# A change to a kernel

A Trainium2 kernel in raw Bass. Each change is traced through the code before it is run; then its result is given, and at the end why.

## The inputs

From the reference program:

~~~python
D_MODEL = 2048
BATCH = 1
SEQ = 512
DEPTH = 1
GRID_W = 64
NA_HEADS = 16
NA_HEAD_DIM = 64
NA_WIDTH = NA_HEADS * NA_HEAD_DIM
NA_WIN_ROWS = 8
NA_WIN_COLS = 16
NA_QBLOCK_COLS = 16
NA_KBLOCK_COLS = NA_QBLOCK_COLS + NA_WIN_COLS
ML_HEADS = 4
ML_HEAD_DIM = 256
ML_WIDTH = ML_HEADS * ML_HEAD_DIM
ML_CHUNK = 128
CONV_WIDTH = 3
D_FF = 5504
LN_EPS = 1e-5
NEG_BIG = -1e30
DEEPNORM_ALPHA = (2 * DEPTH) ** 0.25
DEEPNORM_BETA = (8 * DEPTH) ** -0.25
IN_SIZES = (3 * NA_WIDTH, ML_WIDTH, ML_WIDTH, ML_WIDTH, ML_WIDTH, 4 * ML_HEADS, 2 * D_MODEL)
IN_WIDTH = sum(IN_SIZES)
IN_SPLIT_POINTS = tuple(int(v) for v in np.cumsum(IN_SIZES)[:-1])
kernel_name = "hybrid_natten_mlstm_convglu_deepnorm"
_drawn_inputs = setup_inputs
def setup_inputs(seed: int = 0) -> dict:
    key = jax.random.key(seed)
    ks = jax.random.split(key, 20)
    f32 = jnp.float32
    nrm = lambda k, shape, sc: jax.random.normal(k, shape, f32) * sc
    L = DEPTH
    return {
        "x": nrm(ks[0], (BATCH, SEQ, D_MODEL), 1.0),
        "w_in": nrm(ks[1], (L, D_MODEL, IN_WIDTH), D_MODEL ** -0.5),
        "na_rpb": nrm(ks[2], (L, NA_HEADS, 2 * NA_WIN_ROWS - 1, 2 * NA_WIN_COLS - 1), 0.1),
        "ml_conv_w": nrm(ks[3], (L, CONV_WIDTH, 2 * ML_WIDTH), CONV_WIDTH ** -0.5),
        "ml_conv_b": nrm(ks[4], (L, 2 * ML_WIDTH), 0.02),
        "ml_igate_b": nrm(ks[5], (L, 2 * ML_HEADS), 0.1),
        "ml_fgate_b": jnp.linspace(3.0, 6.0, 2 * ML_HEADS, dtype=f32)[None, :] + nrm(ks[6], (L, 2 * ML_HEADS), 0.1),
        "ml_norm_w": 1.0 + nrm(ks[7], (L, ML_WIDTH), 0.1),
        "w_branch_na": nrm(ks[8], (L, NA_WIDTH, D_MODEL), NA_WIDTH ** -0.5),
        "w_branch_ml": nrm(ks[9], (L, ML_WIDTH, D_MODEL), ML_WIDTH ** -0.5),
        "w_out": nrm(ks[10], (L, D_MODEL, D_MODEL), D_MODEL ** -0.5 * DEEPNORM_BETA),
        "ln1_g": 1.0 + nrm(ks[11], (L, D_MODEL), 0.1),
        "ln1_b": nrm(ks[12], (L, D_MODEL), 0.02),
        "ffn_w_up": nrm(ks[13], (L, D_MODEL, 2 * D_FF), D_MODEL ** -0.5),
        "ffn_conv_w": nrm(ks[14], (L, CONV_WIDTH, D_FF), CONV_WIDTH ** -0.5),
        "ffn_conv_b": nrm(ks[15], (L, D_FF), 0.02),
        "ffn_w_down": nrm(ks[16], (L, D_FF, D_MODEL), D_FF ** -0.5 * DEEPNORM_BETA),
        "ln2_g": 1.0 + nrm(ks[17], (L, D_MODEL), 0.1),
        "ln2_b": nrm(ks[18], (L, D_MODEL), 0.02),
    }
def setup_inputs(seed=0):
    import zlib
    import numpy as np
    out = dict(_drawn_inputs(seed))
    spreads = {}
    factors = {'na_rpb': 8.0,
     'ml_conv_b': 8.0,
     'ml_igate_b': 46.005,
     'ml_norm_w': 3.755,
     'ln1_b': 2.775,
     'ffn_conv_b': 8.0,
     'ln2_b': 2.856}
    for name, (base, spread) in spreads.items():
        noise = np.random.default_rng([zlib.crc32(name.encode()), seed]).standard_normal(out[name].shape)
        drawn = base * np.exp(spread * noise) if base else spread * noise
        out[name] = __import__('jax').numpy.asarray(drawn.astype(out[name].dtype))
    for name, factor in factors.items():
        out[name] = (out[name] * factor).astype(out[name].dtype)
    return out
~~~

## The kernel

This version passes the check below. Parts that the changes do not touch are left out, as marked.

~~~python
import math
import numpy as np
import concourse.bass as bass
from concourse import mybir
from contextlib import ExitStack
F32 = mybir.dt.float32
F32R = mybir.dt.float32r
ACT = mybir.ActivationFunctionType
ALU = mybir.AluOpType
AX = mybir.AxisListType
P = 128
S = 512
D = 2048
KB = D // P
TT = S // P
GRID_W = 64
ROWS = S // GRID_W
# ... lines 18 to 20 left out
STRIP = 8
NJ = GRID_W // QCOLS
KSTART = [min(max(QCOLS * j - WIN_COLS // 2, 0), GRID_W - KCOLS) for j in range(NJ)]
NA_W = 1024
NA_H = 16
ML_W = 1024
ML_H = 4
DFF = 5504
# ... lines 29 to 32 left out
RPB_R, RPB_C = 15, 31
RPB_HEAD = RPB_R * RPB_C
TABLE = 7 * RPB_C + KCOLS + WIN_COLS
PAD = 16
# ... lines 37 to 42 left out
C_MLQ, C_MLK, C_MLV, C_MLO = (3 * NA_W + n * ML_W for n in range(4))
# ... lines 44 to 53 stand in the diff
OPS = (2, 3, 4, 0, 5, 6, 1)
# ... lines 55 to 58 left out
W_STEPS = 2 * W_GROUPS
W_PIECES = ((0, 2), (2, 2))
# ... lines 61 to 66 left out
N_W = 14 * W_STEPS
N_UP = N_W + 7 * FB
# ... lines 69 to 71 left out
N_LEFT = 6
BIAS_DMAS = 2
N_STEPS = 2 * NGROUP
PIECES = ((0, 2), (2, 2), (4, 1))
# ... lines 76 to 78 left out
def regions(held, spare, steps):
    out = []
    for step in range(steps):
        out.append(held)
        q11, q12, q22, q21 = held
        held, spare = (spare, q11, q21, q22), q12
    return out
REGIONS = regions((2, 3, 0, 1), 4, N_STEPS)
W_REGIONS = regions((0, 1, 2, 3), 4, W_STEPS)
# ... lines 88 to 93 left out
PAR_MLW, PAR_MLB, PAR_NW, PAR_G1, PAR_B1 = 0, 48, 64, 72, 88
PAR_FW, PAR_FB = 128, 128 + 3 * FB
PAR_OFF = (0, PAR_FW, PAR_FW + 2 * FB)
FWD_AT = (0, 4, 7, 9)
BWD_AT = (0, 1, 3, 6)
def do(hooks, u):
    for step in hooks.get(u, ()):
# ... lines 101 to 107 left out
def build(nc, x, w_in, na_rpb, ml_conv_w, ml_conv_b, ml_igate_b, ml_fgate_b, ml_norm_w, w_bna, w_bml,
          w_out, ln1_g, ln1_b, w_up, ffn_conv_w, ffn_conv_b, w_down, ln2_g, ln2_b, consts, out):
    ctx = ExitStack()
    with ctx:
        K = 1024
        ARENA = 16640
        def sb(name, shape, offset, dt=F32):
            return nc.alloc_sbuf_tensor_at(name, shape, dt, offset=ARENA + int(offset))
# ... lines 116 to 121 left out
        x_free = sb("x_free", [P, 2, KB, S], 32 * K)
        xt_hi, xt_lo, x_f32 = x_hl[:, 0, :, :], x_hl[:, 1, :, :], x_hl[:, :, :, :].bitcast(F32)
# ... lines 124 to 151 left out
        kt_lo = sb("kt_lo", [P, 2, S], 164 * K, F32R)
# ... lines 153 to 159 stand in the diff
        cv = sb("cv", [P, 2, S], 193 * K)
# ... lines 161 to 173 left out
        gw_tiles = [sb(f"gw{n}", [P, 2, 8, P], at * K, F32R) for n, at in enumerate((16, 24, 160))]
# ... lines 175 to 185 left out
        uw = sb("uw", [P, 3, 2, 8, P], 0, F32R)
        aop = sb("aop", [P, 7, 8, 2, 256], 32 * K, F32R)
        hs = [sb(f"hs{n}", [P, 8, 256], at * K) for n, at in enumerate((24, 160, 8))]
        quad = [[sb(f"quad{n}{q}", [P, 8, P], (at + 4 * q) * K) for q in range(4)] for n, at in enumerate((144, 168))]
# ... lines 190 to 214 left out
        par = sb("par", [P, 3 * P], 202 * K + 512)
# ... lines 216 to 226 left out
        rpb_pad = nc.dram_tensor("rpb_pad", [PAD + NA_H * RPB_HEAD + PAD], F32)
        rdram = nc.dram_tensor("rdram", [ML_H, 2 * S], F32)
# ... lines 229 to 239 stand in the diff
            kb, t = ((k + 8, 0), (k + 8, 1), (k, 0))[o]
            return x_hl[:, :, kb, t * 256:(t + 1) * 256]
        def y_part(j):
            return y_raw[j // 2][:, 2 * (j % 2):2 * (j % 2) + 2, :]
# ... lines 244 to 273 left out
            return step, rest // 2, rest % 2
# ... lines 275 to 283 stand in the diff
                return left_b[:, cols].rearrange("p (b c) -> p b c", b=2), 6
# ... lines 285 to 289 left out
        def uses(step, r):
            return sum(r in held for held in REGIONS[:step + 1])
# ... lines 292 to 304 left out
        ps = ctx.enter_context(nc.psum_tensor("ps", [P, 8, 512], F32))
        x_in = [sem(f"x_in{n}") for n in range(len(X_PIECES))]
        weights_in = [sem(f"weights_in{i}") for i in range(RAW)]
        quad_in = [[sem(f"quad_in{n}{q}") for q in range(4)] for n in range(2)]
        w_quad_in = [sem(f"w_quad_in{n}") for n in range(5)]
        t1_in = [sem(f"t1_in{n}") for n in range(2)]
# ... lines 311 to 313 left out
        w_hi_ready, w_lo_ready, unit_used = sem("w_hi_ready"), sem("w_lo_ready"), sem("unit_used")
# ... lines 315 to 326 left out
        g_out = (s["ident_in"], x_in[0])
        g_in, y_in = (s["wg_in"], s["mask_in"]), (s["const_in"], s["rscr_out"], s["pad_out"], s["gb_in"])
        Y_FROM = (16, 16, 48, 64)
        LATER = {"y_stored": ("par_in", 176), "xs_formed": ("xt_ps", 16), "xs_hi_done": ("xt_hi_done", 16), "xs_lo_done": ("xt_lo_done", 16),
# ... lines 331 to 337 stand in the diff
            free_v bank_read na_qk_done yna_h""".split()
# ... lines 339 to 348 left out
        win = w_in[0]
        @block.sync
        def _(sp):
            def unit(src, shape, u, n, **dims):
# ... lines 353 to 356 left out
                    dst = dst.rearrange(shape, **dims)
# ... lines 358 to 369 stand in the diff
                ml_units(h)
            with sp.Fori(0, 4) as i:
                for k in range(8):
                    unit(wk[:, 4 * (k % 4):4 * (k % 4) + 4, bass.ds(i * 256 + (2 * NA_W + P * (k // 4)), P)], "p (k c) -> p k c",
                         U_NA + i * 24, k, k=4)
# ... lines 375 to 380 left out
            def gate_quadrants(step):
                for q, last_use in ((0, 4), (3, 5), (1, 6), (2, 6)):
# ... lines 383 to 390 left out
                            sp.wait_ge(s["smx_done"], 16)
# ... lines 392 to 423 stand in the diff
                for n, (row, col) in enumerate(((0, 0), (0, 1), (1, 1), (1, 0))):
                    if step == 0:
                        sp.wait_ge(s["g_used"], FROM["g_used"] + N_G)
# ... lines 427 to 446 left out
            def quadrants(step):
# ... lines 448 to 452 left out
                for q, last_use in ((0, 4), (3, 5), (1, 6), (2, 6)):
                    if step >= 2:
                        sp.wait_ge(s["op_lo"], N_W + 7 * (step - 2) + last_use + 1)
                    first = step * P + DFF * (q % 2)
# ... lines 457 to 496 left out
        def _(pool):
# ... lines 498 to 563 left out
            for i in range(1, 4):
# ... lines 565 to 567 left out
# ... lines 568 to 574 stand in the diff
                    for b in range(2):
                        pool.dma_start(x_free[:, 1, 0:4, 256 + b * P:256 + (b + 1) * P], src[b],
                                       accum_op=ALU.add).then_inc((gt1_in[1], s["r_in"])[b], 16)
                    return
                pool.dma_start(gq[step % 2][1][:, :, :], win.rearrange("(k p) c -> p k c", p=P)[:, 0:8, first:first + P],
# ... lines 580 to 586 left out
# ... lines 587 to 598 stand in the diff
                    pool.wait_ge(s["g_lo"], FROM["g_lo"] + N_G)
# ... lines 600 to 603 left out
                pool.dma_start(mg[m % 2][:, :, :], g_dram[m].rearrange("p (g s) -> p g s", g=2)).then_inc(g_in[m % 2], 16)
# ... lines 605 to 610 left out
# ... lines 611 to 617 stand in the diff
# ... lines 618 to 638 left out
            for i, o in enumerate(OPS):
                pool.wait_ge(s["op_used"], w_piece(1, i, 1) + 1)
                w_op(1, o)
# ... lines 642 to 647 stand in the diff
# ... lines 648 to 653 left out
            def add_b11(step):
                pool.wait_ge(quad_in[step % 2][1], quad_count(step))
# ... lines 656 to 719 left out
        def _(act):
# ... lines 721 to 738 left out
            def gate_copy():
                act.wait_ge(s["gate_rows"], 1)
                nc.scalar.activation(gate_parts[:, :], ps[:, 4, :], ACT.Copy).then_inc(s["wg_hi_done"], 1)
# ... lines 742 to 746 left out
            def exp_minus_m():
# ... lines 748 to 755 stand in the diff
                        c = u // 8 - 1
                        for b in range(2):
                            act.wait_ge(s["qk_done"], h * 4 + (2 * c + b + 2))
                            nc.scalar.activation((qt_hi, kt_hi)[c][:, b, :], (qt, kt)[c][:, b, :], ACT.Copy).then_inc(s["qk_hi_done"], 1)
                    if u % 8 == 7:
                        c = u // 8
                        act.wait_ge(unit_used, ub + (8 * (c + 1) + HL))
                        if c < 2:
                            for b in range(2):
# ... lines 765 to 782 stand in the diff
                    act.wait_ge(s["vtr_done"], h + 2)
                    act.wait_ge(s["pv_done"], h * 4 + 1)
                    nc.scalar.activation(vtok_hi[:, :, 0:256], ps[:, 4:6, :].rearrange("p b (t c) -> p (b t) c", t=2),
                                         ACT.Copy).then_inc(s["vtok_done"], 1)
                def decay(c):
                    if c == 0:
                        act.wait_ge(s["rmask_done"], h + 1)
# ... lines 790 to 797 left out
                def weights_hi(c):
# ... lines 799 to 801 left out
                    nc.scalar.activation(wmat_hi[:, 1, bo:bo + (c + 1) * P], wmat[:, 1, bo:bo + (c + 1) * P],
                                         ACT.Copy).then_inc(s["sw_hi_done"], 1)
                def std():
                    act.wait_ge(s["var_done"], h + 1)
                    nc.scalar.activation(rstd[:, :], veps[:, :], ACT.Sqrt).then_inc(s["std_done"], 1)
                return {1: [v_token_major, lambda: decay(0)], 2: [lambda: decay(1)], 3: [lambda: decay(2), lambda: weights_hi(0)],
# ... lines 808 to 814 stand in the diff
                for u in range(8):
                    hi(ub, u8, u + HL)
                    for b, after in enumerate((first_out, 7)):
# ... lines 818 to 824 left out
            def na_qk(i, pr, hooks):
                ub, u8 = i * 24 + U_NA, i * 3 + U_NA // 8
# ... lines 827 to 866 left out
            def gate_hi(n):
# ... lines 868 to 876 left out
                else:
# ... lines 878 to 886 stand in the diff
                nc.scalar.activation(gate_part(n, 0), src, ACT.Copy).then_inc(s["g_hi"], 1)
# ... lines 888 to 914 left out
            def gate_u3(step):
                act.wait_ge(s["g_used"], FROM["g_used"] + 7 * step + 5)
                if step >= 2:
                    act.wait_ge(g_out[step % 2], 16 * (step // 2 + 1))
                nc.scalar.activation(gate_tile(step), bank_halves(gate_bank(step, 1)), ACT.Copy).then_inc(s["g_u3"], 1)
            def gate_lows(step):
                act.wait_ge(s["g_used"], FROM["g_used"] + 7 * step + 7)
                act.wait_ge(s["g_c22"], FROM["g_c22"] + step + 1)
                nc.scalar.activation(gate_tile(step), gate_pair(step, slice(256, 512)), ACT.Copy).then_inc(s["g_low"], 1)
            def na_sigmoid(step):
                act.wait_ge(s["g_na_sum"], FROM["g_na_sum"] + step + 1)
                nc.scalar.activation(gate_tile(step), gate_tile(step), ACT.Sigmoid).then_inc(s["g_na_sg"], 1)
            def ml_sigmoid(step):
                act.wait_ge(s["g_ml_sum"], FROM["g_ml_sum"] + step + 1)
# ... lines 929 to 940 stand in the diff
# ... lines 941 to 947 left out
                    if i == 2 and step:
                        gate_lows(step - 1)
                    if n >= 2:
                        gate_hi(n)
                    if i == 3 and step:
                        na_sigmoid(step - 1)
# ... lines 954 to 968 stand in the diff
# ... lines 969 to 973 left out
                nc.scalar.activation(dst[:, :, 0, :], mb[:, 0:7, :], ACT.Copy).then_inc(s["a_hi_done"], 1)
            for n in range(len(BRANCH)):
                hi(U_MG, U_MG // 8, n + HL)
# ... lines 977 to 983 stand in the diff
                    first, size = W_PIECES[pc]
                    r = W_REGIONS[step][OPERAND[i]]
                    src = w_region[r][:, first:first + size, :]
# ... lines 987 to 1009 left out
                else:
                    step, i, pc = down_place(n)
                    first, size = PIECES[pc]
# ... lines 1013 to 1205 left out
        def _(dve):
# ... lines 1207 to 1277 left out
            clink = Chain(dve, s["link_conv"])
# ... lines 1279 to 1287 stand in the diff
                        c = u // 8 - 1
# ... lines 1289 to 1292 left out
                    if u in (7, 15):
# ... lines 1294 to 1300 stand in the diff
                            nc.vector.scalar_tensor_tensor(cv[:, b, 0:S - 1], pb[:, 1:S], par[:, bass.ds(blk + (PAR_MLW + 32), 1)],
                                                           cv[:, b, 0:S - 1], ALU.mult, ALU.add).then_inc(s["conv_b"], 1)
# ... lines 1303 to 1309 left out
            def mlstm(h):
# ... lines 1311 to 1319 left out
                def weigh(c):
                    dve.wait_ge(s["e_done"], h * 4 + (c + 1))
                    dve.wait_ge(s["qkt_done"], h * 4 + (c + 2))
                    pb = ps[:, 6 + c % 2, :]
# ... lines 1324 to 1358 left out
                    nc.vector.tensor_scalar(veps[:, :], mv[:, :, 1], EPS, None, ALU.add).then_inc(s["var_done"], 1)
                def standardise():
                    dve.wait_ge(s["std_done"], h + 1)
                    mlink(nc.vector.reciprocal(rstd[:, :], rstd[:, :]))
                    for tc in range(4):
                        ins = nc.vector.tensor_scalar(htok[:, tc, :], htok[:, tc, :], mv[:, tc, 0:1], rstd[:, tc:tc + 1],
                                                      ALU.subtract, ALU.mult)
                    ins.then_inc(s["hn_done"], 1)
# ... lines 1367 to 1374 stand in the diff
                        4: [lambda: weigh(2), lambda: weights_lo(1)], 5: [lambda: weigh(3), lambda: weights_lo(2)],
                        6: [lambda: weights_lo(3)],
                        7: [lambda: normalise(0)], 8: [lambda: normalise(1)], 9: [lambda: normalise(2)],
# ... lines 1378 to 1384 stand in the diff
            def na_units(ub, n, hooks):
                for u in range(8):
                    lo(ub, 8 * n + u + HL)
# ... lines 1388 to 1415 left out
            def qk_low(i, pr, which):
                dve.wait_ge(s["na_qk_hi"], i * 4 + (2 * pr + which + 1))
                dve.wait_ge(s["na_vt_ps"], i + 2)
                pb = by_strip(ps[:, (2, 0)[pr] + which, :])
# ... lines 1420 to 1451 left out
                nc.vector.tensor_tensor(gate_part(n, 1), src, gate_part(n, 0).bitcast(F32), ALU.subtract).then_inc(s["g_lo"], 1)
# ... lines 1453 to 1465 left out
            def gate_form(step, j):
                q11, q12, q21, q22 = [gate_quad(step, q) for q in range(4)]
# ... lines 1468 to 1482 left out
            def ml_c22(step):
                dve.wait_ge(s["g_p5"], FROM["g_p5"] + step + 1)
                dve.wait_ge(s["g_u3"], FROM["g_u3"] + step + 1)
                nc.vector.tensor_tensor(p5g, p5g, gate_tile(step), ALU.subtract).then_inc(s["g_c22"], 1)
            def ml_c12(step):
                dve.wait_ge(s["g_u2"], FROM["g_u2"] + step + 1)
                dve.wait_ge(s["g_used"], FROM["g_used"] + 7 * step + 6)
                nc.vector.tensor_tensor(u2g, bank_halves(gate_bank(step, 2)), u2g, ALU.subtract).then_inc(s["g_c12"], 1)
            def na_sum(step):
                dve.wait_ge(s["g_low"], FROM["g_low"] + step + 1)
                nc.vector.tensor_tensor(gate_tile(step), gate_tile(step), gate_pair(step, slice(0, 256)), ALU.add).then_inc(s["g_na_sum"], 1)
            def ml_sum(step):
                dve.wait_ge(s["g_c22"], FROM["g_c22"] + step + 1)
                dve.wait_ge(s["g_c12"], FROM["g_c12"] + step + 1)
                if step >= 2:
                    dve.wait_ge(g_out[step % 2], 16 * (step // 2 + 1))
                nc.vector.tensor_tensor(val_tile(step), x_free[:, 0, 0:4:2, 256:512], x_free[:, 0, 1:4:2, 256:512],
# ... lines 1500 to 1512 stand in the diff
                        ml_c22(step - 1)
                    if i == 2 and step:
                        na_sum(step - 1)
# ... lines 1516 to 1519 left out
                    if i == 1 and step:
# ... lines 1521 to 1535 stand in the diff
# ... lines 1536 to 1565 left out
            def form(step, j):
                q11, q12, q21, q22 = quad[step % 2]
                if j == 1:
                    quad_ready(step, 3)
                    dve.wait_ge(t1_in[step % 2], quad_count(step))
                    ins = nc.vector.tensor_tensor(q12[:, :, :], q12[:, :, :], q22[:, :, :], ALU.add)
                elif j == 2:
                    quad_ready(step, 0)
                    dve.wait_ge(s["t_formed"], T_W + 3 * step + 1)
                    ins = nc.vector.tensor_tensor(q11[:, :, :], q11[:, :, :], q12[:, :, :], ALU.subtract)
                else:
                    quad_ready(step, 2)
                    dve.wait_ge(s["t_formed"], T_W + 3 * step + 2)
                    ins = nc.vector.tensor_tensor(q12[:, :, :], q12[:, :, :], q21[:, :, :], ALU.add)
                ins.then_inc(s["t_formed"], 1)
            def operand_lo(n):
                dve.wait_ge(s["op_hi"], n + 1)
                if n < N_W:
                    step, i, pc = w_place(n)
                    first, size = W_PIECES[pc]
                    src, w = w_region[W_REGIONS[step][OPERAND[i]]][:, first:first + size, :], dw[:, n % 3, :, :, :]
                elif n < N_UP:
                    step, i = divmod(n - N_W, 7)
                    src, w = quad[step % 2][(0, 1, 1, 2, 0, 3, 1)[i]][:, :, :], uw[:, n % 3, :, :, :]
                elif n < N_UP + N_LEFT:
                    src, w = left_piece(n - N_UP)[0], dw[:, n % 3, :, :, :]
                else:
                    step, i, pc = down_place(n)
                    first, size = PIECES[pc]
                    src, w = region[REGIONS[step][OPERAND[i]]][:, first:first + size, :], dw[:, n % 3, :, 0:size, :]
                nc.vector.tensor_tensor(w[:, 1, :, :], src, w[:, 0, :, :].bitcast(F32), ALU.subtract).then_inc(s["op_lo"], 1)
# ... lines 1597 to 1609 left out
                nc.vector.tensor_tensor(a, a, b, op).then_inc(s["t_formed"], 1)
# ... lines 1611 to 1695 left out
# ... lines 1696 to 1703 stand in the diff
# ... lines 1704 to 1709 left out
                nc.vector.scalar_tensor_tensor(nmu[:, :], mv[:, :, 0], -1.0, rstd[:, :], ALU.mult, ALU.mult).then_inc(ready, 1)
# ... lines 1711 to 1728 left out
            for k in range(8):
# ... lines 1730 to 1732 left out
                if k == 6:
# ... lines 1734 to 1740 stand in the diff
                dve.wait_ge(s["op_used"], N_W + 7 * step + 6)
# ... lines 1742 to 1862 left out
                nc.vector.tensor_tensor(a, a, b, op).then_inc(s["t_formed"], 1)
# ... lines 1864 to 1962 left out
        def _(pe):
# ... lines 1964 to 1972 left out
            def two_by_two(ub, k, ko, bank, act_hi, act_lo):
                unit_ready(ub, k)
                for kk in range(2):
                    for o in range(2):
                        cols = slice((2 * kk + o) * P, (2 * kk + o + 1) * P)
                        kb = 2 * ko + kk
                        last = three(ps[:, bank + o, :], whi[:, k % HL, cols], wlo[:, k % HL, cols],
                                     act_hi[:, kb, :], act_lo[:, kb, :], kb == 0, kb == KB - 1)
                last.then_inc(unit_used, 1)
# ... lines 1982 to 2025 left out
            def exponent_columns():
                pe.wait_ge(s["rows_a"], 1)
                pe.wait_ge(s["em_row"], 1)
                for d in range(2):
                    for c in range(4):
# ... lines 2031 to 2035 left out
# ... lines 2036 to 2047 stand in the diff
                    pe.wait_ge(s["free_v"], h + 2)
                    pe.wait_ge(s["y_mul"], h * 2 + 1)
                    for b in range(2):
                        for c in range(TT):
                            last = transpose(ps[:, 4 + c // 2, (c % 2) * 256 + b * P:(c % 2) * 256 + (b + 1) * P],
                                             vt[:, b, c * P:(c + 1) * P])
# ... lines 2054 to 2065 left out
                def values(tc):
# ... lines 2067 to 2072 left out
                    for d in range(2):
                        cs = list(range(tc + 1)) if d == 0 else list(range(tc, 4))
                        for c in cs:
                            slot = FWD_AT[c] + tc - c if d == 0 else BWD_AT[c] + tc
# ... lines 2077 to 2089 left out
            pe.wait_ge(s["ident_in"], 16)
# ... lines 2091 to 2103 stand in the diff
                    do(hooks, k)
# ... lines 2105 to 2110 left out
            def v_tiles(i):
# ... lines 2112 to 2114 left out
                for t in range(7):
                    first = P * t if t < 4 else ROWS * STRIP + P * (t - 4)
# ... lines 2117 to 2142 left out
            def na_values(i, pr, bank=4):
# ... lines 2144 to 2150 left out
                                      pt[:, hh, 2 * j + half, :], start=half == 0, stop=half == 1)
# ... lines 2152 to 2158 stand in the diff
                na_v(i, plus({0: [lambda: na_values(i - 1, 0)]}, attend(i - 1, 1, 1)))
# ... lines 2160 to 2166 left out
                return mm(ps[:, bank, 0:256], gw(n)[:, 1, k, :], a[:, 0, :], start=False, stop=k == 7, skip_group_check=True)
# ... lines 2168 to 2174 stand in the diff
                    if i == 0:
                        pe.wait_ge(s["g_na_sum"], FROM["g_na_sum"] + step - 1) if step >= 2 else pe.wait_ge(s["pt_done"], 15) if step \
# ... lines 2177 to 2190 left out
                    for part in range(2):
                        if part:
                            pe.wait_ge(s["g_lo"], FROM["g_lo"] + n + 1)
                        for k in range(8):
                            last = gate_block(n, k, part)
                    last.then_inc(s["g_used"], 1)
                    do(hooks, n)
            for n, (m, branch, kq) in enumerate(BRANCH):
                if kq == 0:
# ... lines 2200 to 2210 stand in the diff
                    pe.wait_ge(s["ylo_done"], 4 * branch + 2 * kq + 2)
                y_hi, y_lo = ((yml_hi, yml_lo), (yna_hi, yna_lo))[branch]
                four_by_one(U_MG, n, kq, 8, ps[:, 2 * (m % 4) + branch, :], y_hi, y_lo)
            def add_three(o, a_hi, a_lo, b_hi, b_lo, first, last):
                mm(o, a_hi, b_hi, start=first, stop=False, skip_group_check=True)
# ... lines 2216 to 2269 left out
            for step in range(FB):
                for i in range(7):
# ... lines 2272 to 2282 left out
                        pe.wait_ge(s["u2_copied"], W_STEPS + step + 1)
# ... lines 2284 to 2290 stand in the diff
                        for k in range(8):
# ... lines 2292 to 2380 left out
~~~

## The check

Each version is built for the chip and then run in the instruction-level simulator with its race detector on. The run must end, and the outputs must be finite and agree with the reference within bounds. A version can fail by a data race, a semaphore race, a deadlock, NaN or inf, wrong values, a read of memory that it has not written, or a refusal by the build. The simulator fills memory that was never written with NaN and refuses most reads of bytes that still belong to an earlier tile.

## Change 1, to the kernel above

~~~diff
--- before.py
+++ after.py
@@ -44,10 +44,17 @@
 C_GATE = 3 * NA_W + 4 * ML_W
 C_MERGE = C_GATE + 4 * ML_H
 U_ML = 0
-U_NA = U_ML + ML_H * 32
+U_NA = U_ML + ML_H * 24
 U_MG = U_NA + 4 * 24
 U_END = U_MG + KB * 4
-N_G = 7 * KB
+GS = KB + ML_H
+O_AT = 6
+N_G = 7 * GS
+def g_slot(step):
+    return KB + step - O_AT if O_AT <= step < O_AT + ML_H else step if step < O_AT else step - ML_H
+def g_first(step, right):
+    slot = g_slot(step)
+    return C_MLO + (2 * (slot - KB) + right) * P if slot >= KB else C_MERGE + D * right + slot * P
 BRANCH = [(2 * i + half, branch, kq) for i in range(KB // 2)
           for half, branch in (((0, 0), (1, 0), (0, 1), (1, 1)) if i == 0 else ((0, 0), (0, 1), (1, 0), (1, 1))) for kq in range(2)]
 LAST_UNIT = [max(n for n, (b, _, _) in enumerate(BRANCH) if b == m) for m in range(KB)]
@@ -153,7 +160,6 @@
         qt_hi = sb("qt_hi", [P, 2, S], 189 * K, F32R)
         kt_hi = sb("kt_hi", [P, 2, S], 197 * K, F32R)
         vt = sb("vt", [P, 2, S], 168 * K)
-        ot = sb("ot", [P, 2, S], 172 * K)
         rbc = sb("rbc", [P, 2, S], 181 * K)
         rmask = sb("rmask", [P, 2, S], 185 * K)
         yt = rmask
@@ -229,11 +235,13 @@
         hn_dram = nc.dram_tensor("hn_dram", [S, D], F32).ap()
         h_dram = nc.dram_tensor("h_dram", [S, D], F32).ap()
         y_dram = nc.dram_tensor("y_dram", [P, KB, S], F32).ap()
-        g_dram = nc.dram_tensor("g_dram", [KB, P, 2 * S], F32).ap()
+        g_dram = nc.dram_tensor("g_dram", [GS, P, 2 * S], F32).ap()
         m_dram = nc.dram_tensor("m_dram", [W_PAIRS * W_GROUPS, P, 7 * 512], F32).ap()
         a_dram = nc.dram_tensor("a_dram", [PAIRS * NGROUP, P, 7 * 512], F32).ap()
+        def ml_bank(h, c):
+            return 2 * ((3 * h + c) % 2)
         def gw(n):
-            return gw_tiles[0] if n == 0 else gw_tiles[2 - n % 3]
+            return gw_tiles[n if n < 2 else (n + 1) % 3]
         def x_op(o, k):
             if o >= 3:
                 return x_sum[:, o - 3, k, :, :]
@@ -275,9 +283,9 @@
         def in_pair(half):
             return mb[:, 2:8:5, :] if half == 0 else mb[:, 0:2, :]
         def quad_count(step):
-            return 16 * (8 + step // 2 + 1)
+            return 16 * (GS // 2 + step // 2 + 1)
         def region_count(step, r):
-            return 16 * (30 - r // 4 + uses(step, r))
+            return 16 * (22 + GS // 2 - r // 4 + uses(step, r))
         def left_piece(m):
             if m in (2, 5):
                 cols = slice(1024 * (m == 5), 1024 * (m == 5) + 1024)
@@ -331,7 +339,7 @@
                   "g_formed": ("wg_lo_done", 2), "g_hi": ("gate_rows", 2), "g_lo": ("cols_ps", 1), "g_used": ("par_done", 1),
                   "g_seed": ("wg_hi_done", 2), "g_p5": ("em_row", 1), "g_u2": ("exp_fx", 1), "g_u3": ("log_fx", 1),
                   "g_low": ("neg_fx", 1), "g_c22": ("rows_a", 1), "g_c12": ("cols_done", 1), "g_na_sum": ("par_ps", 1),
-                  "g_ml_sum": ("pool_set", 5), "g_na_sg": ("rmask_done", 4), "g_ml_sg": ("var_done", 4)}
+                  "g_ml_sum": ("pool_set", 5), "y_gated": ("std_done", ML_H), "g_na_sg": ("rmask_done", 4), "g_ml_sg": ("var_done", 4)}
         s.update({n: s[first] for n, (first, _) in LATER.items()})
         FROM = {n: count for n, (_, count) in LATER.items()}
         STARTS_AT_ONE = """w_done qk_done vtr_done y_mul pv_done na_vt_ps mix_done qkt_done pv_free
@@ -358,12 +366,12 @@
                 sp.dma_start(dst, src).then_inc(weights_in[n % RAW], 16)
             wk = win.rearrange("(k p) c -> p k c", p=P)
             def ml_units(h):
-                for c, col in enumerate((C_MLQ, C_MLK, C_MLV, C_MLO)):
+                for c, col in enumerate((C_MLQ, C_MLK, C_MLV)):
                     for k in range(8):
                         if isinstance(h, int) and c == 0 and k in X_FIRST:
                             sp.wait_ge(x_in[X_FIRST[k]], 16)
                         unit(wk[:, 2 * k:2 * k + 2, bass.ds(h * 256 + col, 256)], "p (k c) -> p k c",
-                             U_ML + h * 32, 8 * c + k, k=2)
+                             U_ML + h * 24, 8 * c + k, k=2)
             sp.dma_start(ident[:, :], consts[:, 0:P]).then_inc(s["ident_in"], 16)
             ml_units(0)
             with sp.Fori(1, ML_H) as h:
@@ -392,32 +400,32 @@
                     else:
                         sp.wait_ge(s["g_lo"], FROM["g_lo"] + 7 * (step - 2) + last_use + 1)
                     if (step, q) == (1, 1):
-                        src = win[0:1024, C_MERGE + D + step * P:C_MERGE + D + (step + 1) * P].rearrange("(a b p) c -> b p a c", a=4, b=2)
+                        src = win[0:1024, g_first(step, 1):g_first(step, 1) + P].rearrange("(a b p) c -> b p a c", a=4, b=2)
                         for b in range(2):
                             sp.dma_start(x_free[:, 1, 0:4, 256 + b * P:256 + (b + 1) * P],
                                          src[b]).then_inc((gq_in[1][1], x_in[1])[b], 16)
                         continue
-                    first = C_MERGE + D * (q % 2) + step * P
+                    first = g_first(step, q % 2)
                     sp.dma_start(gq[step % 2][q][:, :, :],
                                  wk[:, 8 * (q // 2):8 * (q // 2) + 8, first:first + P]).then_inc(gq_in[step % 2][q], 16)
             def store_gates(step):
                 sp.wait_ge(s["g_na_sg"], FROM["g_na_sg"] + step + 1)
                 sp.wait_ge(s["g_ml_sg"], FROM["g_ml_sg"] + step + 1)
-                sp.dma_start(g_dram[step].rearrange("p (j t) -> p j t", j=4),
+                sp.dma_start(g_dram[g_slot(step)].rearrange("p (j t) -> p j t", j=4),
                              x_free[:, (step + 1) % 2, 4:8, 256:512]).then_inc(g_out[step % 2], 16)
-            for step in range(KB):
+            for step in range(GS):
                 gate_quadrants(step)
                 if step >= 3:
                     store_gates(step - 3)
-            store_gates(KB - 3)
-            sp.wait_ge(s["g_lo"], FROM["g_lo"] + 7 * (KB - 1))
+            store_gates(GS - 3)
+            sp.wait_ge(s["g_lo"], FROM["g_lo"] + 7 * (GS - 1))
             for n, (m, branch, kq) in enumerate(BRANCH):
                 w = (wbm, wbn)[branch]
                 unit(w[:, 4 * kq:4 * kq + 4, m * P:(m + 1) * P], "p (k c) -> p k c", U_MG, n, k=4)
                 if n == RAW - 1:
-                    store_gates(KB - 2)
+                    store_gates(GS - 2)
                 elif n == RAW + 1:
-                    store_gates(KB - 1)
+                    store_gates(GS - 1)
             def w_quadrants(step):
                 g, half = step // 2, step % 2
                 last = w_piece(step - 1, 0, 0)
@@ -568,7 +576,7 @@
                 store_pair(i - 1, 1)
             def add_upper(step):
                 pool.wait_ge(gq_in[step % 2][1], gq_count(step))
-                first = C_MERGE + step * P
+                first = g_first(step, 0)
                 if step == 1:
                     pool.wait_ge(x_in[1], 32)
                     src = win[0:1024, first:first + P].rearrange("(a b p) c -> b p a c", a=4, b=2)
@@ -587,12 +595,12 @@
             pool.wait_ge(s["y_stored"], FROM["y_stored"] + 16 * 12)
             for n in range(2):
                 pool.dma_start(y_raw[n][:, :, :], y_dram[:, 4 * n:4 * n + 4, :]).then_inc(y_in[n], 16)
-            for step in range(3, KB):
+            for step in range(3, GS):
                 add_upper(step)
-            pool.wait_ge(s["g_used"], FROM["g_used"] + 7 * (KB - 1) + 1)
+            pool.wait_ge(s["g_used"], FROM["g_used"] + 7 * (GS - 1) + 1)
             pool.wait_ge(s["yna_h"], 9)
             pool.dma_start(y_raw[2][:, :, :], y_dram[:, 8:12, :]).then_inc(y_in[2], 16)
-            pool.wait_ge(g_out[0], 16 * (KB // 2 + 1))
+            pool.wait_ge(g_out[0], 16 * (GS // 2 + 1))
             pool.dma_start(y_raw[3][:, :, :], y_dram[:, 12:16, :]).then_inc(y_in[3], 16)
             def load_gates(m):
                 if m == 0:
@@ -611,7 +619,7 @@
             def x_piece(h, n):
                 src = x[0, 2 * h * P:(2 * h + 2) * P, n * 512:(n + 1) * 512]
                 pool.dma_start(res_tile(h, n), src.rearrange("(t p) c -> p t c", p=P)).then_inc(res_piece_in[n], 16)
-            pool.wait_ge(g_out[1], 16 * (KB // 2 + 1))
+            pool.wait_ge(g_out[1], 16 * (GS // 2 + 1))
             load_gates(0)
             load_gates(1)
             for p in range(W_PAIRS * W_GROUPS - 1):
@@ -642,6 +650,13 @@
             pool.wait_ge(quad_in[0][1], quad_count(0))
             pool.dma_start(quad[0][1][:, :, :], w_up[0].rearrange("(k p) c -> p k c", p=P)[:, 0:8, 0:P],
                            accum_op=ALU.add).then_inc(t1_in[0], 16)
+            n, q12 = N_W + 1, quad[0][1][:, :, :]
+            pool.wait_ge(t1_in[0], quad_count(0))
+            pool.wait_ge(s["op_hi"], n + 1)
+            pool.wait_ge(s["op_lo"], n)
+            nc.gpsimd.tensor_tensor(uw[:, n % 3, 1, :, :], q12, uw[:, n % 3, 0, :, :].bitcast(F32), ALU.subtract).then_inc(s["op_lo"], 1)
+            pool.wait_ge(quad_in[0][3], quad_count(0))
+            nc.gpsimd.tensor_tensor(q12, q12, quad[0][3][:, :, :], ALU.add).then_inc(s["t_formed"], 1)
             for c in range(4):
                 pool.wait_ge(s["hn_cols_a"], c + 1)
                 pool.wait_ge(s["hn_cols_v"], c + 1)
@@ -748,8 +763,8 @@
                 act.wait_ge(s["rows_a"], 1)
                 nc.scalar.activation(ex[:, :, :], mrow[:, :, :], ACT.Exp, scale=-1.0).then_inc(s["em_row"], 1)
             def ml_projections(h, hooks, first=0):
-                ub, u8 = h * 32 + U_ML, h * 4 + U_ML // 8
-                for u in range(32):
+                ub, u8 = h * 24 + U_ML, h * 3 + U_ML // 8
+                for u in range(24):
                     if u >= first:
                         hi(ub, u8, u + HL)
                     if u in (8, 16):
@@ -765,18 +780,15 @@
                                 blk = h * 2 + (8 * c + b)
                                 act.wait_ge(s["qk_done"], h * 4 + ((1 + b if c else 0) + 1))
                                 act.wait_ge(s["qkt_done"], h * 4 + 1)
-                                nc.scalar.activation(cv[:, b, :], ps[:, 2 * c + b, :], ACT.Identity,
+                                nc.scalar.activation(cv[:, b, :], ps[:, ml_bank(h, c) + b, :], ACT.Identity,
                                                      scale=par[:, bass.ds(blk + (PAR_MLW + 16), 1)],
                                                      bias=par[:, bass.ds(blk + PAR_MLB, 1)]).then_inc(s["conv_a"], 1)
                             for b in range(2):
                                 act.wait_ge(s["conv_b"], h * 4 + (2 * c + b + 1))
                                 nc.scalar.activation(sg[:, b, :], cv[:, b, :], ACT.Sigmoid).then_inc(s["conv_sg"], 1)
-                        elif c == 2:
+                        else:
                             act.wait_ge(s["vtr_done"], h + 1)
-                            nc.scalar.activation(vt[:, :, :], ps[:, 0:2, :], ACT.Copy).then_inc(s["free_v"], 1)
-                        else:
-                            act.wait_ge(s["y_mul"], h * 2 + 1)
-                            nc.scalar.activation(ot[:, :, :], ps[:, 2:4, :], ACT.Sigmoid).then_inc(s["bank_read"], 1)
+                            nc.scalar.activation(vt[:, :, :], ps[:, ml_bank(h, c):ml_bank(h, c) + 2, :], ACT.Copy).then_inc(s["free_v"], 1)
                     do(hooks, u)
             def mlstm(h):
                 def v_token_major():
@@ -808,7 +820,7 @@
                         4: [lambda: decay(3), lambda: weights_hi(1)], 5: [lambda: weights_hi(2)], 6: [lambda: weights_hi(3)],
                         11: [std]}
             ml_projections(0, {4: [gate_weights], 6: [lambda: act.wait_ge(s["par_done"], 1)], 8: [gate_copy], 10: [log1p_exp], 18: [exp_minus_m]}, first=4)
-            with act.Fori(0, ML_H - 1) as h:
+            for h in range(ML_H - 1):
                 ml_projections(h + 1, mlstm(h))
             def na_v(i, hooks, first_out=3):
                 ub, u8 = i * 24 + U_NA, i * 3 + U_NA // 8
@@ -878,9 +890,9 @@
                     act.wait_ge(s["g_formed"], FROM["g_formed"] + 3 * step + {2: 1, 4: 2, 6: 3}[i])
                 if n < 2:
                     act.wait_ge(unit_used, U_MG - 2 + HL)
-                elif n == 2:
-                    act.wait_ge(s["g_used"], FROM["g_used"] + 1)
-                elif n == 3:
+                elif n < 4:
+                    act.wait_ge(s["g_used"], FROM["g_used"] + n - 1)
+                elif n == 4:
                     act.wait_ge(s["s_done"], 16)
                 else:
                     act.wait_ge(s["g_used"], FROM["g_used"] + n - 2)
@@ -929,12 +941,14 @@
                 nc.scalar.activation(val_tile(step), val_tile(step), ACT.Sigmoid).then_inc(s["g_ml_sg"], 1)
             def y_hi(j):
                 act.wait_ge(y_in[j // 2], Y_FROM[j // 2] + 16)
-                act.wait_ge(s["g_used"], FROM["g_used"] + 7 * (KB - 1) + (2, 5)[j // 4])
+                if j < ML_H:
+                    act.wait_ge(s["y_gated"], FROM["y_gated"] + j + 1)
+                act.wait_ge(s["g_used"], FROM["g_used"] + 7 * (GS - 1) + (2, 5)[j // 4])
                 nc.scalar.activation(y_split(j)[0], y_part(j), ACT.Copy).then_inc(s["yhi_done"], 1)
             tail = softmax(3, 1, 0)
             hooks = plus({1: [lambda: y_out(3, 0)]}, {4: tail[1], 9: tail[2], 8: tail[5], 13: tail[6]}, {15: [lambda: y_out(3, 1, 6)]},
-                         {7 * (KB - 1) + i: [lambda j=j: y_hi(j) for j in js] for i, js in ((4, (0,)), (5, (1, 2)), (6, (3,)))})
-            for step in range(KB):
+                         {7 * (GS - 1) + i: [lambda j=j: y_hi(j) for j in js] for i, js in ((4, (0,)), (5, (1, 2)), (6, (3,)))})
+            for step in range(GS):
                 for i in range(7):
                     n = 7 * step + i
                     if i == 3:
@@ -954,15 +968,15 @@
                     if i == 5 and step:
                         ml_sigmoid(step - 1)
                     do(hooks, n)
-            gate_u3(KB - 1)
+            gate_u3(GS - 1)
             act.wait_ge(s["g_used"], FROM["g_used"] + N_G - 1)
             for k in range(HL):
                 hi(U_MG, U_MG // 8, k)
-            gate_lows(KB - 1)
+            gate_lows(GS - 1)
             for j in range(4, 8):
                 y_hi(j)
-            na_sigmoid(KB - 1)
-            ml_sigmoid(KB - 1)
+            na_sigmoid(GS - 1)
+            ml_sigmoid(GS - 1)
             def pair_hi(p):
                 act.wait_ge(s["s_formed"], p + 1)
                 dst = mh[0]
@@ -977,7 +991,7 @@
                 if n % 8 == 1 and n > 8:
                     pair_hi(n // 8 - 1)
             def loaded(n):
-                return quad_in[n // 4][n % 4], 16 * (30 - n // 4)
+                return quad_in[n // 4][n % 4], 16 * (22 + GS // 2 - n // 4)
             def operand_hi(n):
                 if n < N_W:
                     step, i, pc = w_place(n)
@@ -1279,9 +1293,9 @@
             mlink = Chain(dve, s["link_ml"])
             ML_LINKS = 4 * 5 + 2
             def ml_projections(h, hooks, first=0):
-                ub = h * 32 + U_ML
+                ub = h * 24 + U_ML
                 clink.loop(h * 4)
-                for u in range(32):
+                for u in range(24):
                     if u >= first:
                         lo(ub, u + HL)
                     if u in (8, 16):
@@ -1294,7 +1308,7 @@
                         c = u // 8
                         for b in range(2):
                             blk = h * 2 + (8 * c + b)
-                            pb = ps[:, 2 * c + b, :]
+                            pb = ps[:, ml_bank(h, c) + b, :]
                             dve.wait_ge(s["conv_a"], h * 4 + (2 * c + b + 1))
                             clink(nc.vector.scalar_tensor_tensor(cv[:, b, 1:S], pb[:, 0:S - 1], par[:, bass.ds(blk + PAR_MLW, 1)],
                                                                  cv[:, b, 1:S], ALU.mult, ALU.add))
@@ -1367,8 +1381,8 @@
                 def y_gate():
                     for b in range(2):
                         dve.wait_ge(s["yps_done"], h * 2 + (b + 1))
-                        nc.vector.scalar_tensor_tensor(yt[:, b, :], ps[:, 4 + b, :], par[:, bass.ds(h * 2 + (PAR_NW + b), 1)], ot[:, b, :],
-                                                       ALU.mult, ALU.mult).then_inc(s["y_mul"], 1)
+                        nc.vector.tensor_scalar(yt[:, b, :], ps[:, 4 + b, :], par[:, bass.ds(h * 2 + (PAR_NW + b), 1)], None,
+                                                ALU.mult).then_inc(s["y_mul"], 1)
                 def count_links():
                     assert mlink.k == ML_LINKS
                 return {0: [mask_rows], 1: [v_low], 2: [lambda: weigh(0)], 3: [lambda: weigh(1), lambda: weights_lo(0)],
@@ -1378,7 +1392,7 @@
                         10: [lambda: normalise(3), variance], 12: [standardise], 15: [y_gate, count_links]}
             ml_projections(0, gate_hooks, first=4)
             dve.wait_ge(s["const_in"], 16)
-            with dve.Fori(0, ML_H - 1) as h:
+            for h in range(ML_H - 1):
                 ml_projections(h + 1, mlstm(h))
             nlink = Chain(dve, s["link_na"])
             NA_LINKS = 8
@@ -1500,13 +1514,20 @@
                                         ALU.add).then_inc(s["g_ml_sum"], 1)
             def y_lo(j):
                 dve.wait_ge(s["yhi_done"], j + 1)
-                dve.wait_ge(s["g_used"], FROM["g_used"] + 7 * (KB - 1) + (3, 6)[j // 4])
+                dve.wait_ge(s["g_used"], FROM["g_used"] + 7 * (GS - 1) + (3, 6)[j // 4])
                 high, low = y_split(j)
                 nc.vector.tensor_tensor(low, y_part(j), high.bitcast(F32), ALU.subtract).then_inc(s["ylo_done"], 1)
+            def y_gated(step):
+                j = step - O_AT
+                y = y_part(j).rearrange("p a (b t) -> p (a b) t", b=2)
+                dve.wait_ge(y_in[j // 2], Y_FROM[j // 2] + 16)
+                dve.wait_ge(s["g_na_sg"], FROM["g_na_sg"] + step + 1)
+                dve.wait_ge(s["g_ml_sg"], FROM["g_ml_sg"] + step + 1)
+                nc.vector.tensor_tensor(y, y, x_free[:, (step + 1) % 2, 4:8, 256:512], ALU.mult).then_inc(s["y_gated"], 1)
             tail = softmax(3, 1, 0)
             hooks = plus({2: tail[0], 4: tail[2], 6: tail[1], 9: tail[3]},
-                         {7 * (KB - 1) + i: [lambda j=j: y_lo(j) for j in js] for i, js in ((5, (0,)), (6, (1,)))})
-            for step in range(KB):
+                         {7 * (GS - 1) + i: [lambda j=j: y_lo(j) for j in js] for i, js in ((5, (0,)), (6, (1,)))})
+            for step in range(GS):
                 for i in range(7):
                     n = 7 * step + i
                     if i == 0 and step:
@@ -1521,15 +1542,17 @@
                         ml_c12(step - 1)
                     if i == 2 and step:
                         ml_sum(step - 1)
+                    if i == 6 and O_AT < step <= O_AT + ML_H:
+                        y_gated(step - 1)
                     do(hooks, n)
             y_lo(2)
-            ml_c22(KB - 1)
+            ml_c22(GS - 1)
             y_lo(3)
             for k in range(HL):
                 lo(U_MG, k)
-            ml_c12(KB - 1)
-            na_sum(KB - 1)
-            ml_sum(KB - 1)
+            ml_c12(GS - 1)
+            na_sum(GS - 1)
+            ml_sum(GS - 1)
             for j in range(4, 8):
                 y_lo(j)
             link = Chain(dve, s["link_mg"])
@@ -1696,8 +1719,6 @@
             c12_w(last)
             operand_lo(N_W)
             w_stats(0, 3, s["c12_done"], W_STEPS)
-            operand_lo(N_W + 1)
-            form(0, 1)
             c21_w(last)
             w_stats(1, 2, s["c21_done"], W_STEPS)
             def norm_stats(var, std, ready):
@@ -1734,7 +1755,7 @@
                     operand_lo(N_W + 2)
             def c22(step):
                 dve.wait_ge(s["p5_copied"], W_STEPS + step + 1)
-                dve.wait_ge(s["bank_read"], ML_H + 1 + step + 1)
+                dve.wait_ge(s["bank_read"], step + 2)
                 nc.vector.tensor_tensor(p5c, p5c, gate[:, :], ALU.subtract).then_inc(s["c22_done"], 1)
             def c12(step):
                 dve.wait_ge(s["u2_copied"], W_STEPS + step + 1)
@@ -2036,12 +2057,15 @@
                         last = transpose(ps[:, 4, at:at + 4], ex[:, d, cs], ML_H)
                 last.then_inc(s["cols_ps"], 1)
             def ml_projections(h, hooks, ahead={}):
-                ub = h * 32 + U_ML
-                for c, (free, n) in enumerate((("free_v", 1), ("bank_read", 1), ("conv_b", 2), ("conv_b", 4))):
-                    pe.wait_ge(s[free], h * (1 if c < 2 else 4) + n)
+                ub = h * 24 + U_ML
+                for c in range(3):
+                    if c == 1:
+                        pe.wait_ge(s["free_v"], h + 1)
+                    elif h or c:
+                        pe.wait_ge(s["conv_b"], h * 4 + c)
                     for k in range(8):
                         do(ahead, 8 * c + k)
-                        two_by_two(ub, 8 * c + k, k, 2 * (c % 2), xt_hi, xt_lo)
+                        two_by_two(ub, 8 * c + k, k, ml_bank(h, c), xt_hi, xt_lo)
                         do(hooks, 8 * c + k)
             def mlstm(h):
                 def v_token_major():
@@ -2091,13 +2115,13 @@
             ml_projections(0, {8: [gates], 9: [fold_gates], 20: [exponent_columns]},
                            plus({0: [lambda: x_columns(0)]}, {k: [lambda k=k: x_columns(k + 1)] for k in range(7)}, {7: [columns]}))
             pe.wait_ge(s["cols_done"], 1)
-            with pe.Fori(0, ML_H - 1) as h:
+            for h in range(ML_H - 1):
                 ml_projections(h + 1, mlstm(h))
             def na_v(i, hooks):
                 for k in range(8):
                     if k % 4 == 0:
                         if isinstance(i, int):
-                            pe.wait_ge(s["free_v"], ML_H + 1)
+                            pe.wait_ge(s["conv_b"], 4 * ML_H)
                         else:
                             pe.wait_ge(s["na_qk_done"], i * 4 + k // 4)
                     four_by_one(i * 24 + U_NA, k, k % 4, KB, ps[:, k // 4, :], xt_hi, xt_lo)
@@ -2152,7 +2176,7 @@
                 last.then_inc(s["ypv_done"], 1)
             last_head = mlstm(ML_H - 1)
             na_v(0, {u: f for u, f in last_head.items() if u < 8})
-            pe.wait_ge(s["bank_read"], ML_H + 1)
+            pe.wait_ge(s["free_v"], ML_H + 1)
             na_qk(0, 0, {u - 8: f for u, f in last_head.items() if u >= 8})
             na_qk(0, 1, plus({0: [lambda: v_tiles(0)]}, attend(0, 0, 2)))
             with pe.Fori(1, 4) as i:
@@ -2168,7 +2192,7 @@
             na_values(3, 0)
             tail = attend(3, 1, 0)
             hooks = plus({0: tail[0], 5: tail[4], 10: tail[5]}, {12: [lambda: na_values(3, 1, 6)]})
-            for step in range(KB):
+            for step in range(GS):
                 for i in range(7):
                     n = 7 * step + i
                     pe.wait_ge(s["g_hi"], FROM["g_hi"] + n + 1)
@@ -2200,11 +2224,11 @@
                     if m >= 4:
                         pe.wait_ge(s["mix_done"], m - 2)
                     elif m == 0:
-                        pe.wait_ge(s["g_na_sum"], FROM["g_na_sum"] + KB - 1)
+                        pe.wait_ge(s["g_na_sum"], FROM["g_na_sum"] + GS - 1)
                     elif m == 1:
-                        pe.wait_ge(s["g_na_sum"], FROM["g_na_sum"] + KB) if branch else pe.wait_ge(s["g_c12"], FROM["g_c12"] + KB - 1)
+                        pe.wait_ge(s["g_na_sum"], FROM["g_na_sum"] + GS) if branch else pe.wait_ge(s["g_c12"], FROM["g_c12"] + GS - 1)
                     elif m == 2:
-                        pe.wait_ge(s["g_c12"], FROM["g_c12"] + KB) if branch else pe.wait_ge(s["g_na_sum"], FROM["g_na_sum"] + KB)
+                        pe.wait_ge(s["g_c12"], FROM["g_c12"] + GS) if branch else pe.wait_ge(s["g_na_sum"], FROM["g_na_sum"] + GS)
                     else:
                         pe.wait_ge(s["yna_h"], 9)
                 if m < 2:
@@ -2284,7 +2308,7 @@
                     elif i == 5:
                         pe.wait_ge(s["p5_copied"], W_STEPS + step + 1)
                     elif i == 6:
-                        pe.wait_ge(s["bank_read"], ML_H + 1 + step + 1)
+                        pe.wait_ge(s["bank_read"], step + 2)
                     for part in range(2):
                         if part:
                             pe.wait_ge(s["op_lo"], n + 1)
~~~

### Trace

1. Hunks in order.
- Constants: `U_NA` = 96, `GS` = 20, `N_G` = 140, new `g_slot` and `g_first`.
- `ot` removed. `g_dram` has 20 slots. New `ml_bank`. `gw` rotation changed.
- `quad_count`, `region_count` and `loaded` re-based on `GS`. `y_gated` aliased to `std_done` from 4.
- Sync: 24 units per head, gate loads through `g_first`, stores through `g_slot`.
- Pool: `g_first`, ends at `GS`, two new `nc.gpsimd.tensor_tensor` (`op_lo`, `t_formed`).
- ACT: 24 units, no o sigmoid, unrolled heads, new `gate_hi` waits, `y_hi` waits on `y_gated`.
- DVE: `y_gate` becomes `tensor_scalar`, new `y_gated(step)`, `operand_lo(N_W + 1)` and `form(0, 1)` removed, `bank_read` re-based.
- PE: new bank waits, `na_v` on `conv_b`, `na_qk` on `free_v`.

2. Slots. Steps 0-5 give 0-5, steps 6-9 give 16-19, step 10 gives 6, step 19 gives 15: each once. Step 6 loads `C_MLO` left and `C_MLO + 128` right, the two channel blocks of head 0; step 9 loads blocks 6 and 7. Step 1 keeps slot 1, so its special split load reads the same columns as before.

3. Projection banks. `ml_bank`: head 0 uses 0,2,0; head 1 uses 2,0,2; head 3 uses 2,0,2. Is every reuse covered?
- c=2 reuses the bank of c=0 and waits `conv_b` >= 4h+2, the last DVE reads of both blocks; the ACT read precedes them through `conv_a`.
- c=1 reuses the previous head's c=2 and waits `free_v` >= h+1. It starts at one, so head 1 needs the copy of head 0.
- c=0 reuses the previous head's c=1 and waits `conv_b` >= 4h.
- `na_v(0)` takes banks 0 and 1, last held by head 3 c=1, and waits `conv_b` >= 16. `na_qk(0, 0)` starts on bank 2, last held by head 3 c=2, and waits `free_v` >= 5.

All are closed. ACT and DVE use the same `ml_bank`.

4. Removed waits. The o block held `y_mul` >= 2h+1 on ACT. PE's `v_token_major` still waits for that count before its transposes, and ACT's waits `vtr_done` >= h+2, which follows them. `bank_read` now keeps only its initial one until the FFN: `step + 2` equals the old count minus four.

5. Hooks in a 24-unit loop. Printed keys reach 20 (PE), 18 (ACT) and 15 (DVE `y_gate`). `gate_hooks` on DVE is left out; a key of 24 or more would be lost, but no printed line shows one.

6. Unrolling. `mlstm` and `ml_projections` already took Python ints (head 0 and `ML_H - 1`). `count_links` asserted 22 for both earlier traces of `mlstm`, so the chain count restarts per call. The lambdas capture the parameter `h`, not the loop variable. `elif h or c` needs an int, which PE now has.

7. `gw` tiles. n=0..6 gives 0,1,0,1,2,0,1. n=2 waits `g_used` 1 (n=0 done), n=3 waits 2 (n=1 done), n=4 is the first use of the 160K tile and waits `s_done` 16, n=5 waits 3 (n=2 done), and n=6 waits 4 (n=3 done). At the end ACT starts `hi(U_MG...)` after `N_G - 1` = 139 uses, with only n=139 open: (140)%3 = 2, the 160K tile, just as 111 was under the old formula. The rotation change keeps the last product off the low tiles.

8. Counts. Ten gate loads per parity: `quad_count(0)` = 176, formerly 144. `22 + GS // 2` = 32, formerly 30, two more per semaphore. Step 19 has the parity of 15, so the parity-based tiles at the tail agree. `g_out` ends at 16 + 160 = 176 = 16*(10+1). `gate_bank` is left out; a period of 2 or 4 would be unaffected.

9. `y_gated`. DVE loop steps 7..10 at i=6 call steps 6..9, j=0..3. `y_part(j)` is [P,2,512], which "p a (b t) -> p (a b) t" turns into [P,4,256]. The gate side is `x_free[:, (step + 1) % 2, 4:8, 256:512]`, also [P,4,256], in the order stored and read back as "(g s)". Both operands are fp32 in SBUF. `y_in`, `g_na_sg` and `g_ml_sg` are waited.
Does this deadlock? `ml_sigmoid(step)` runs on ACT at i=5 of the same loop step and needs `ml_sum` from DVE i=2, already past.

10. Does step+2 overwrite the gate tile under `y_gated(step)`? `gate_u3(step + 2)` waits `g_used` for 7*(step+2)+5 products. The last of those needs a `g_lo` issued by DVE after `y_gated`. The Trainium skill states that the VectorE queue is strict FIFO and that the next DVE op waits for the pipe to empty, so the read is over. The DMA store of the same tile only reads.

11. Consumers. `y_hi(j)` waits for 4+j+1 on the aliased `std_done`; the four ACT increments were all waited on by `standardise` earlier. ML y is now norm times weight, then times sigmoid(o): the same product. The `y_raw[0:2]` loads follow `y_stored`, as before.

12. Pool instructions. n = `N_W + 1`: the source is quad 1, as in `operand_lo`. Pool waits `t1_in` 176, `op_hi` n+1 for the ACT half, and `op_lo` >= n, so DVE's `operand_lo(N_W)` and all its earlier work are complete. Both operands are in SBUF, which is legal for GpSimd.

13. Can DVE's `operand_lo(N_W + 2)` raise `op_lo` before Pool does? It waits `op_hi` N_W+3, whose source is the formed q12, so ACT must have seen Pool's `t_formed` (ACT's exact wait is left out). Pool's second op follows its first. The skill warns that Pool cores are not mutually ordered, but the hazard named is reading partitions another core wrote. Here both ops use the same partitions and the overlap is a write after a read. Completion of the second on all cores implies the first.

14. `t_formed`: DVE's `form(0, 2)` waits `T_W + 1`, now met by Pool, whose increment follows DVE's earlier ones through `op_lo`. `quad_in[0][3]` is waited on Pool. The old DVE already waited for `op_hi` N_W+2 at this point, so ACT reaches it without later DVE work, and Pool's following `hn_cols` work comes after.

15. Weighing. No printed line gives a fault. The riskiest access is Pool's update of q12 and the shared `op_lo`, closed by `pool.wait_ge(s["op_hi"], n + 1)`, `pool.wait_ge(s["op_lo"], n)` and the `t_formed` chain. The residual risk is in hidden counts and in `gate_hooks`. The forecast is a pass.

Verdict before the run: it passes the check (chance of passing: 76 in 100).

### Result

The version passed the check. It also gave the right result on a Trainium2 chip.

## Why change 1 passed

A near version failed with a data race:

~~~text
RaceCondition: Single-core race (core 0)
WRITE(wlo_51) without proper synchronization with prior op READ(gw1_109) which is PE instruction #5573, but this WRITE is only synchronized with PE instructions through #5572.
Prior Instruction I-18549 :  PE Matmult wait:S[log_fx]>=21 out=[dt.float32@ps_set+1536:[[4096, 128], [1, 512]]] in=[dt.float32r@x_hl_52_set+4352:[[16384, 128], [8192, 2], [1, 256]], dt.float32r@gw1_109_set:[[2048, 128], [1, 128]]] start_tensor_calc=False stop_tensor_calc=False tile_size=(128, 128) tile_position=(0, 0) 
[cut]
~~~

From that version to this one:

~~~diff
--- before.py
+++ after.py
@@ -242,5 +242,5 @@
             return 2 * ((3 * h + c) % 2)
         def gw(n):
-            return gw_tiles[0] if n == 0 else gw_tiles[2 - n % 3]
+            return gw_tiles[n if n < 2 else (n + 1) % 3]
         def x_op(o, k):
             if o >= 3:
@@ -891,7 +891,7 @@
                 if n < 2:
                     act.wait_ge(unit_used, U_MG - 2 + HL)
-                elif n == 2:
-                    act.wait_ge(s["g_used"], FROM["g_used"] + 1)
-                elif n == 3:
+                elif n < 4:
+                    act.wait_ge(s["g_used"], FROM["g_used"] + n - 1)
+                elif n == 4:
                     act.wait_ge(s["s_done"], 16)
                 else:
~~~

The place most easily broken is the hand-over of the weight tiles to the branch units. After its last `gate_u3`, ACT waits only for `N_G - 1` = 139 products and then runs `hi(U_MG, U_MG // 8, k)`; DVE follows with `lo(U_MG, k)`. Product 139 may still be reading its weights, so its tile must lie clear of the low tiles.

With `GS` = 20 the last index moves from 111 to 139. The near version's `gw_tiles[2 - n % 3]` gives tile 1 for 139, where it gave tile 2 for 111. The message shows a write of `wlo` against a PE read of `gw1`, ordered only through #5572 while the reader is #5573. The reader's wait, `S[log_fx]>=21`, is 1 + 20 on the aliased `g_u3`, so it belongs to step 19. The read is likely the first matmul of product 139 and the writer likely `lo`; the message names neither.

The line `gw_tiles[n if n < 2 else (n + 1) % 3]` puts 139 on tile 2 and 138 on tile 1, which the 139 wait covers. The first use of tile 2 moves from product 3 to 4, so `s_done` moves to `n == 4`. The deciding rule is the message's: a write must be ordered after every earlier read of its bytes by another engine. The layout of `wlo` is left out.

The trace in hindsight. The forecast was right. Step 7 decided it: it recounts the rotation 0,1,0,1,2,0,1, gives tile 2 for product 139 and says this "keeps the last product off the low tiles", which is the near version's race.

Step 10 overstates: "the next DVE op waits for the pipe to empty". The Trainium skill's VectorE page adds "A next op that is not held starts earlier". The order of the gate tile's read before its overwrite is still accepted by the run.

Step 15 calls Pool's update of q12 the riskiest access; the run that failed points to the tile rotation instead.

Steps 5, 8 and 13 rested on left-out lines: `gate_hooks`, `gate_bank` and ACT's wait for the formed operand. The pass and the chip run settle these doubts for this kernel.

To carry over. When a change alters the length of a loop whose buffers rotate by index, recompute which buffer the last iteration holds, and check it against any later write that waits for all but that iteration; recheck the first use of each buffer too.
